# A change to a kernel

A Trainium2 kernel in Tile for eight cores. Each change is traced through the code before it is run; then its result is given, and at the end why.

## The inputs

From the reference program:

~~~python
D_MODEL = 1024
BATCH = 1
SEQ = 512
DEPTH = 2
N_HEADS = 16
HEAD_DIM = D_MODEL // N_HEADS
N_MIXERS = 2
GRID_W = 64
NA_ROWS = 8
NA_COLS = 16
DIL_GROUPS = ((128, 1), (512, 4), (2048, 16))
N_GROUPS = len(DIL_GROUPS)
BAND_BLOCK = 128
D_FF = -(-8 * D_MODEL // (3 * 256)) * 256
RMS_EPS = 1e-6
NEG_INF = -1e30
N_A_LAYERS = (DEPTH + 1) // 2
N_B_LAYERS = DEPTH // 2
kernel_name = "hybrid_natten_dilated_encoder"
_drawn_inputs = setup_float32
def setup_float32(seed: int = 0) -> dict:
    key = jax.random.key(0)
    ks = jax.random.split(key, 14)
    d = D_MODEL
    def w(k, shape, fan_in):
        return jax.random.normal(k, shape, jnp.float32) * fan_in ** -0.5
    def gain(k):
        return 1.0 + 0.02 * jax.random.normal(k, (DEPTH, d), jnp.float32)
    return {
        "x": jax.random.normal(ks[0], (BATCH, SEQ, d), jnp.float32),
        "norm_mix_pre": gain(ks[1]),
        "norm_mix_post": gain(ks[2]),
        "norm_ffn_pre": gain(ks[3]),
        "norm_ffn_post": gain(ks[4]),
        "na_w_qkv": w(ks[5], (N_A_LAYERS, d, 3 * d), d),
        "na_w_o": w(ks[6], (N_A_LAYERS, d, d), d),
        "na_rpb": 0.5 * jax.random.normal(ks[7], (N_A_LAYERS, N_HEADS, 2 * NA_ROWS - 1, 2 * NA_COLS - 1), jnp.float32),
        "dil_w_qkv": w(ks[8], (N_B_LAYERS, d, N_GROUPS * 3 * d), d),
        "dil_w_o": w(ks[9], (N_B_LAYERS, d, d), d),
        "ffn_w_gate": w(ks[10], (DEPTH, d, D_FF), d),
        "ffn_w_up": w(ks[11], (DEPTH, d, D_FF), d),
        "ffn_w_down": w(ks[12], (DEPTH, D_FF, d), D_FF),
    }
def setup_float32(seed=0):
    import zlib
    import numpy as np
    out = dict(_drawn_inputs(seed))
    spreads = {}
    factors = {'norm_ffn_post': 3.418}
    for name, (base, spread) in spreads.items():
        noise = np.random.default_rng([zlib.crc32(name.encode()), seed]).standard_normal(out[name].shape)
        drawn = base * np.exp(spread * noise) if base else spread * noise
        out[name] = __import__('jax').numpy.asarray(drawn.astype(out[name].dtype))
    for name, factor in factors.items():
        out[name] = (out[name] * factor).astype(out[name].dtype)
    return out
def setup_inputs():
    return {k: jnp.asarray(v).astype(jnp.bfloat16) for k, v in setup_float32(0).items()}
~~~

## The kernel

This version passes the check below. Parts that the changes do not touch are left out, as marked.

~~~python
from contextlib import ExitStack
import numpy as np
import ml_dtypes
from concourse import bass, mybir
import concourse.kernels.custom_comms.mesh as mesh
RG = [list(range(8))]
BF = mybir.dt.bfloat16
F32 = mybir.dt.float32
ALU = mybir.AluOpType
ACTF = mybir.ActivationFunctionType
NEG = -1e30
EPS = 1e-6
FF = 352
FT = (128, 128, 96)
WIN = ((0, 192), (64, 320), (192, 448), (320, 512))
def input_shard_spec():
    dev = ("core_a", "core_b", "hbm")
    return {
        "x": (None, dev, None),
        "na_rpb": (None, dev, None, None),
        "ffn_w_down": (None, dev, None),
        "ffn_w_gate": (None, None, dev),
        "ffn_w_up": (None, None, dev),
    }
def _l0_mask():
    q = np.arange(128)
    dc, out = q // 8, np.zeros((128, 3, 256), np.float32)
    dk = np.arange(256) // 8
    for j, b in enumerate((0, 1, 3)):
        c = 16 * b + dc
        cs = np.clip(c - 8, 0, 48)
        k = 16 * b - 8 + dk
        ok = (k[None, :] >= cs[:, None]) & (k[None, :] < cs[:, None] + 16)
        out[:, j] = np.where(ok, 0.0, NEG)
    return out.reshape(128, 768)
def _l1_dist():
    q = np.arange(128)[:, None]
    k = np.arange(256)[None, :] - 64
    d0 = np.abs(q - k)
    a = np.where(d0 <= 64, -d0, NEG)
    l = np.arange(128)
    d1 = np.abs(l[:, None] - l[None, :])
    b = np.where(d1 <= 64, -4.0 * d1, NEG)
    same = (l[:, None] % 4) == (l[None, :] % 4)
    c = np.where(same, -16.0 * np.abs(l[:, None] // 4 - l[None, :] // 4), NEG)
    return np.concatenate([a, b, c], axis=1).astype(np.float32)
def _perm_tables():
    nat = np.arange(512).reshape(4, 128)
    res = np.stack([4 * np.arange(128) + r for r in range(4)])
    E = np.zeros((128, 4, 128), np.float32)
    F = np.zeros((128, 4, 128), np.float32)
    me = np.zeros((128, 4, 4), np.float32)
    mf = np.zeros((128, 4, 4), np.float32)
    for r in range(4):
        for b in range(4):
            hit = (res[r][:, None] == nat[b][None, :]).astype(np.float32)
            E[:, r] = np.maximum(E[:, r], hit)
            F[:, b] = np.maximum(F[:, b], hit.T)
            me[:, r, b] = hit.max(1)
            mf[:, b, r] = hit.max(0)
    return np.concatenate([E.reshape(128, 512), F.reshape(128, 512), me.reshape(128, 16), mf.reshape(128, 16)], 1)
def kernel(tc, ins, outs):
    nc = tc.nc
    out = outs[0]
    bf16 = ml_dtypes.bfloat16
    ident_d = nc.inline_tensor(np.eye(128, dtype=bf16), name="c_ident")
    q_ = np.arange(128)
    flip_d = nc.inline_tensor(((15 - q_[:, None] // 8 == q_[None, :] // 8) & (q_[:, None] % 8 == q_[None, :] % 8)).astype(bf16), name="c_flip")
    mask_d = nc.inline_tensor(_l0_mask().astype(bf16), name="c_mask")
    dist_d = nc.inline_tensor(_l1_dist().astype(bf16), name="c_dist")
    perm_d = nc.inline_tensor(_perm_tables(), name="c_perm")
    slope_d = nc.inline_tensor((2.0 ** (-8.0 * np.arange(1, 17) / 16)).astype(np.float32).reshape(1, 16), name="c_slope")
    rscr = nc.dram_tensor("rscr", [2 * 15 * 48], BF)
    zero_d = nc.inline_tensor(np.zeros((30, 17), bf16), name="c_zero")
    def after(dma, gate):
        tc.add_manual_dep(dma.ins, gate.ins.name,
                          mybir.DependencyInfo(mybir.DependencyClass.Sync, mybir.DependencyReason.DATA), reason="pace")
    with ExitStack() as es:
        P1 = es.enter_context(tc.sbuf_pool(name="one", bufs=1))
        W = es.enter_context(tc.sbuf_pool(name="wts", bufs=1))
        A = es.enter_context(tc.sbuf_pool(name="act", bufs=2))
        PS = es.enter_context(tc.psum_pool(name="ps", bufs=1))
        def mm_ps(name="mm"):
            return PS.tile([128, 512], F32, name=name, tag="mm", bufs=3)
        def s_ps(name="s"):
            return PS.tile([128, 512], F32, name=name, tag="s", bufs=2)
        def t_ps(name="t"):
            return PS.tile([128, 512], BF, name=name, tag="t", bufs=2)
        def o_ps(name="o"):
            return PS.tile([128, 512], F32, name=name, tag="o", bufs=1)
        x0 = P1.tile([64, 1024], BF, name="x0")
        nc.sync.dma_start(out=x0[:], in_=ins["x"][0, :, :])
        graw0 = P1.tile([16, 128], BF, name="graw0")
        nc.scalar.dma_start(out=rscr[:].rearrange("(a h f) -> h a f", h=2, f=48)[:, :, 8:39], in_=ins["na_rpb"][0, :, :, :])
        pads = rscr[:].rearrange("(r f) -> r f", f=48)
        nc.gpsimd.dma_start(out=pads[:, 0:8], in_=zero_d[:, 0:8])
        nc.gpsimd.dma_start(out=pads[:, 39:48], in_=zero_d[:, 8:17])
        nc.scalar.dma_start(out=graw0[:], in_=ins["norm_mix_pre"][:, :].rearrange("l (k j) -> (l k) j", j=128))
        ident = P1.tile([128, 128], BF, name="ident")
        nc.scalar.dma_start(out=ident[:], in_=ident_d[:])
        pid = nc.sync.partition_id()
        wq0 = W.tile([128, 8, 384], BF, name="wq0")
        src = ins["na_w_qkv"][0, :, :].rearrange("(kt p) (t c) -> p kt t c", p=128, t=3)
        for t_ in range(3):
            nc.sync.dma_start(out=wq0[:, :, t_ * 128:(t_ + 1) * 128], in_=src[:, :, t_, bass.ds(pid * 128, 128)])
        flip = P1.tile([128, 128], BF, name="flip")
        raw = P1.tile([128, 8, 64], BF, name="raw")
        mask = P1.tile([128, 3, 256], BF, name="mask")
        dist = P1.tile([128, 512], BF, name="dist")
        perm = P1.tile([128, 1056], F32, name="perm")
        slope = P1.tile([128, 2], F32, name="slope")
        nc.sync.dma_start(out=flip[:], in_=flip_d[:])
        graw = P1.tile([48, 128], BF, name="graw")
        for n_, nm in enumerate(("norm_mix_post", "norm_ffn_pre", "norm_ffn_post")):
            nc.sync.dma_start(out=graw[n_ * 16:(n_ + 1) * 16, :], in_=ins[nm][:, :].rearrange("l (k j) -> (l k) j", j=128))
        nc.sync.dma_start(out=mask[:].rearrange("p a b -> p (a b)"), in_=mask_d[:])
        def load_l1_consts(gate):
            after(nc.sync.dma_start(out=dist[:], in_=dist_d[:]), gate)
            after(nc.sync.dma_start(out=perm[:], in_=perm_d[:]), gate)
            after(nc.sync.dma_start(out=slope[:], in_=slope_d[0:1, bass.ds(pid * 2, 2)].to_broadcast([128, 2])), gate)
        wo = [W.tile([128, 8, 1024], BF, name=f"wo{l}") for l in range(2)]
        wg = [W.tile([128, 8, FF], BF, name=f"wg{l}") for l in range(2)]
        wu = [W.tile([128, 8, FF], BF, name=f"wu{l}") for l in range(2)]
        wd = [W.tile([128, 3, 1024], BF, name=f"wd{l}") for l in range(2)]
        wq1 = W.tile([128, 8, 1152], BF, name="wq1")
        def load_wo(l, gate):
            v = ins[("na_w_o", "dil_w_o")[l]][0, :, :].rearrange("(kt p) n -> p kt n", p=128)
            for a in range(0, 8, 2):
                after(nc.sync.dma_start(out=wo[l][:, a:a + 2, :], in_=v[:, a:a + 2, :]), gate)
        def load_gu(l, gate):
            for w, nm in ((wg[l], "ffn_w_gate"), (wu[l], "ffn_w_up")):
                v = ins[nm][l, :, :].rearrange("(kt p) n -> p kt n", p=128)
                for a in range(0, 8, 4):
                    after(nc.sync.dma_start(out=w[:, a:a + 4, :], in_=v[:, a:a + 4, :]), gate)
        def load_wd(l, gate):
            after(nc.sync.dma_start(out=wd[l][:, 0:2, :], in_=ins["ffn_w_down"][l, 0:256, :].rearrange("(t p) n -> p t n", p=128)), gate)
            after(nc.sync.dma_start(out=wd[l][0:96, 2, :], in_=ins["ffn_w_down"][l, 256:352, :]), gate)
        def load_q1(ts, gate):
            v = ins["dil_w_qkv"][0, :, :].rearrange("(kt p) (t c) -> p kt t c", p=128, t=9)
            for t_ in ts:
                after(nc.sync.dma_start(out=wq1[:, :, t_ * 128:(t_ + 1) * 128], in_=v[:, :, t_, bass.ds(pid * 128, 128)]), gate)
        mhalf = P1.tile([128, 32], F32, name="mhalf")
        nc.vector.memset(mhalf[:], -0.5)
        ones = P1.tile([128, 128], BF, name="ones")
        nc.vector.memset(ones[:], 1.0 / 1024)
        nc.vector.memset(ones[:, 1:2], 2.0 / 1024)
        one32 = P1.tile([32, 128], F32, name="one32")
        nc.vector.memset(one32[:], 1.0)
        warm = P1.tile([128, 1], F32, name="warm")
        nc.scalar.activation(out=warm[:], in_=mhalf[:, 0:1], func=ACTF.Exp)
        junk = P1.tile([64, 512], BF, name="junk")
        junk2 = P1.tile([64, 512], BF, name="junk2")
        ss = P1.tile([64, 2], F32, name="ss0")
        nc.scalar.activation(out=junk[:], in_=x0[:, 0:512], func=ACTF.Square, accum_out=ss[:, 0:1])
        for i in range(8):
            tsrc = bass.AP(tensor=rscr, offset=(7 - i) * 96, ap=[[1, 16], [48, 16], [1, 32]])
            nc.scalar.dma_start(out=raw[i:128:8, :, :].rearrange("p a (h b) -> p (a h) b", h=2), in_=tsrc)
        nc.vector.tensor_tensor_reduce(out=junk2[:], in0=x0[:, 512:1024], in1=x0[:, 512:1024], scale=1.0, scalar=0.0,
                                       op0=ALU.mult, op1=ALU.add, accum_out=ss[:, 1:2])
        ms0 = P1.tile([64, 1], F32, name="ms0")
        nc.vector.tensor_tensor(out=ms0[:], in0=ss[:, 0:1], in1=ss[:, 1:2], op=ALU.add)
        nc.vector.tensor_scalar(out=ms0[:], in0=ms0[:], scalar1=1.0 / 1024, scalar2=EPS, op0=ALU.mult, op1=ALU.add)
        rs0 = P1.tile([64, 1], F32, name="rs0")
        nc.gpsimd.tensor_tensor(out=rs0[:], in0=ms0[:], in1=mhalf[0:64, 0:1], op=ALU.pow)
        h0 = P1.tile([64, 1024], BF, name="h0")
        nc.vector.tensor_scalar(out=h0[:], in0=x0[:], scalar1=rs0[:], scalar2=None, op0=ALU.mult)
        def gcol(kind, l):
            return gain[:, kind * 16 + l * 8:kind * 16 + l * 8 + 8].unsqueeze(2).to_broadcast([128, 8, 32])
        def k3(ap):
            return ap.rearrange("p (k t) -> p k t", k=8)
        def gather(mine, nm, c):
            ev = A.tile([128, 8, 256], BF, name="ev" + nm, tag=f"ev{c}", bufs=1)
            mesh.tile_mesh_allgather_device(tc, ev[:], mine[:].rearrange("p k t -> p (k t)"), "R p f -> S p R f",
                                            replica_groups=RG, stream=c)
            return ev[:].rearrange("p r (k t) -> p r k t", k=8)
        gps0 = t_ps("gps0")
        nc.tensor.transpose(gps0[:, 0:16], graw0[:], ident[0:16, 0:16])
        gain = P1.tile([128, 64], F32, name="gain")
# ... lines 179 to 183 left out
        for c in range(2):
            mine = A.tile([128, 8, 32], BF, name="mine0", tag=f"mine{c}", bufs=1)
# ... lines 186 to 192 left out
        for c in range(2):
            x_ = A.tile([128, 8, 32], F32, name="xT0", tag=f"x{c}")
# ... lines 195 to 197 left out
        for c in range(2):
            s_ = A.tile([32, 1], F32, name="Sx0", tag=f"sx{c}")
            nc.vector.tensor_copy(s_[:], ms0[c * 32:(c + 1) * 32, :])
            Sx.append(s_)
        bias0 = P1.tile([128, 2, 640], F32, name="bias0")
        bias1 = P1.tile([128, 2, 512], F32, name="bias1")
        Pw = [P1.tile([128, 256], BF, name=f"Pw{u}") for u in range(8)]
# ... lines 205 to 207 left out
        def tok_sum(ps, j, src, col):
            for k in range(8):
                nc.tensor.matmul(ps[0:32, j:j + 1], lhsT=src[:, k, :], rhs=ones[:, col:col + 1], start=(k == 0), stop=(k == 7))
        def inv_sqrt(ms, nm, c):
            rs = A.tile([32, 1], F32, name="rs" + nm, tag=f"rs{nm[0]}{c}")
            nc.gpsimd.tensor_tensor(out=rs[:], in0=ms, in1=mhalf[0:32, 0:1], op=ALU.pow)
            dg = A.tile([32, 32], F32, name="dg" + nm, tag=f"dg{nm[0]}{c}")
            nc.vector.tensor_scalar(out=dg[:], in0=ident[0:32, 0:32], scalar1=rs[:], scalar2=None, op0=ALU.mult)
            return rs, dg
        def spread(ps, j, dg):
            nc.tensor.matmul(ps[:, j:j + 32], lhsT=one32[:], rhs=dg[:], start=True, stop=True)
            return ps[:, j:j + 32].unsqueeze(1).to_broadcast([128, 8, 32])
        def act3(nm, c, dt, tag):
            return A.tile([128, 8, 32], dt, name=nm, tag=f"{tag}{c}", bufs=2 if tag == "x" else 1)
        def norms(y_gen, x, Sx, g1, g2, nm, c):
            y = yield from y_gen
            yg = act3("yg" + nm, c, F32, "yg")
            nc.vector.tensor_tensor(out=yg[:], in0=y, in1=g1, op=ALU.mult)
            sq = act3("sq" + nm, c, BF, "sq")
            nc.scalar.activation(out=sq[:], in_=y, func=ACTF.Square)
            p2 = act3("p2" + nm, c, BF, "p2")
            nc.scalar.activation(out=p2[:], in_=yg[:], func=ACTF.Square)
            p1 = act3("p1" + nm, c, BF, "p1")
            nc.vector.tensor_tensor(out=p1[:], in0=yg[:], in1=x[:], op=ALU.mult)
            yield
            ps = s_ps("st" + nm)
            tok_sum(ps, 0, sq, 0)
            tok_sum(ps, 1, p2, 0)
            tok_sum(ps, 2, p1, 1)
            ms = A.tile([32, 1], F32, name="ms" + nm, tag=f"ms{c}")
            nc.vector.tensor_scalar(out=ms[:], in0=ps[0:32, 0:1], scalar1=EPS, scalar2=None, op0=ALU.add)
            rs, dg = inv_sqrt(ms[:], "p" + nm, c)
            ab = A.tile([32, 2], F32, name="ab" + nm, tag=f"ab{c}")
            nc.vector.tensor_copy(ab[:], ps[0:32, 1:3])
            u = A.tile([32, 1], F32, name="u" + nm, tag=f"u{c}")
            nc.vector.scalar_tensor_tensor(out=u[:], in0=ab[:, 0:1], scalar=rs[:], in1=ab[:, 1:2], op0=ALU.mult, op1=ALU.add)
            v = A.tile([32, 1], F32, name="v" + nm, tag=f"sx{c}")
            nc.vector.scalar_tensor_tensor(out=v[:], in0=u[:], scalar=rs[:], in1=Sx[:], op0=ALU.mult, op1=ALU.add)
            nc.vector.tensor_scalar(out=v[:], in0=v[:], scalar1=EPS, scalar2=None, op0=ALU.max)
            yield
            rb = spread(ps, 32, dg)
            tt = act3("tt" + nm, c, F32, "tt")
            nc.vector.tensor_tensor(out=tt[:], in0=yg[:], in1=rb, op=ALU.mult)
            xn = act3("xn" + nm, c, F32, "x")
            nc.vector.tensor_tensor(out=xn[:], in0=tt[:], in1=x[:], op=ALU.add)
            xg = act3("xg" + nm, c, F32, "xg")
            nc.vector.tensor_tensor(out=xg[:], in0=xn[:], in1=g2, op=ALU.mult)
            rs2, dg2 = inv_sqrt(v[:], "q" + nm, c)
            yield
            rb2 = spread(ps, 64, dg2)
            mine = act3("mine" + nm, c, BF, "mine")
            nc.vector.tensor_tensor(out=mine[:], in0=xg[:], in1=rb2, op=ALU.mult)
            return xn, v, gather(mine, nm, c)
        class Steps:
            def __init__(self, gen):
                self.gen, self.out, self.done = gen, None, False
            def go(self, n=1):
                for _ in range(n):
                    if not self.done:
                        try:
                            next(self.gen)
                        except StopIteration as e:
                            self.out, self.done = e.value, True
                return self
            def end(self):
                while not self.done:
                    self.go()
                return self.out
        turn = [0]
        def evac(dst, src, scale=None, eng=None):
            if eng is None:
                turn[0] ^= 1
                eng = "a" if turn[0] else "v"
            if eng == "a":
                return nc.scalar.copy(dst, src) if scale is None else nc.scalar.activation(out=dst, in_=src, func=ACTF.Copy, scale=scale)
            if scale is None:
                return nc.vector.tensor_copy(dst, src)
            return nc.vector.tensor_scalar(out=dst, in0=src, scalar1=scale, scalar2=None, op0=ALU.mult)
        def partial_sum(c, nk, w_of, rhs_of, nm, eng=None):
            mine = A.tile([128, 8, 8, 32], BF, name="pm" + nm, tag=f"pm{c}", bufs=1)
# ... lines 288 to 296 left out
            rc = A.tile([128, 8, 256], BF, name="rc" + nm, tag=f"rc{c}", bufs=1)
            mesh.tile_mesh_alltoall_device(tc, rc[:], mine[:].rearrange("p r k t -> p r (k t)"), replica_groups=RG, stream=c)
            return rc
        def add_up(rc, nm):
            y = o_ps("y" + nm)
            for r in range(8):
                nc.tensor.matmul(y[:, 0:256], lhsT=ident[:], rhs=rc[:, r, :], start=(r == 0), stop=(r == 7))
            return k3(y[:, 0:256])
            yield
        def send_o(ob, nm, c):
            rc = A.tile([128, 8, 32], BF, name="ro" + nm, tag=f"ro{c}", bufs=1)
            mesh.tile_mesh_alltoall_device(tc, rc[:], ob[:], replica_groups=RG, stream=c)
            return rc
# ... lines 310 to 318 left out
        def softmax_unit(ps, W_, bias, negm, sm, u, pt):
            sn = A.tile([128, 256], F32, name="sn", tag="sn", bufs=3)
            nc.vector.tensor_tensor_reduce(out=sn[:, 0:W_], in0=ps, in1=bias, scale=-1.0, scalar=3e38,
                                           op0=ALU.add, op1=ALU.min, accum_out=negm[:, u:u + 1])
            nc.scalar.activation(out=pt, in_=sn[:, 0:W_], func=ACTF.Exp, scale=-1.0,
                                 bias=negm[:, u:u + 1], accum_out=sm[:, u:u + 1])
        def stats(nm):
            return (A.tile([128, 8], F32, name="negm" + nm, tag="negm" + nm), A.tile([128, 8], F32, name="sm" + nm, tag="sm" + nm))
        def turn_p(Ps, eng):
            tp = t_ps()
            for h in range(2):
                for z in range(2):
                    nc.tensor.transpose(tp[:, (h * 2 + z) * 128:(h * 2 + z + 1) * 128], Ps[h][:, z * 128:(z + 1) * 128], ident[:])
            pts = A.tile([128, 512], BF, name="pts", tag="pts", bufs=4)
            evac(pts[:], tp[:], None, eng)
            return pts
        def pv(pts, b, vz, O):
            for h in range(2):
                for z in range(2):
                    nc.tensor.matmul(O[:, b * 128 + h * 64:b * 128 + (h + 1) * 64], lhsT=pts[:, (h * 2 + z) * 128:(h * 2 + z + 1) * 128],
                                     rhs=vz(h, z), start=(z == 0), stop=(z == 1))
        def win_scores(qT, kT, b, bias, negm, sm):
            w0, w1 = WIN[b]
            o = 64 if b == 0 else 0
# ... lines 343 to 347 left out
        def win_v(V, b):
            def vz(h, z):
                v = (b + z) % 4
                return V[:, v * 128 + h * 64:v * 128 + (h + 1) * 64]
            return vz
        def scale_o(O, w, b, nm, n=1):
            os_ = A.tile([128, n * 128], BF, name="os" + nm, tag="os" + nm, bufs=4 // n)
            nc.vector.tensor_tensor(out=os_[:].rearrange("p (x d) -> p x d", d=64), in0=O[:, b * 128:(b + n) * 128].rearrange("p (x d) -> p x d", d=64),
                                    in1=w[:, b * 2:(b + n) * 2].unsqueeze(2).to_broadcast([128, 2 * n, 64]), op=ALU.mult)
            return os_
        def proj(ev, w, c0):
            ps = mm_ps()
            for k in range(8):
                i = nc.tensor.matmul(ps[:, 0:256].rearrange("p (r t) -> p r t", r=8), lhsT=w[:, k, c0:c0 + 128], rhs=ev[:, :, k, :],
                                     start=(k == 0), stop=(k == 7))
            return ps[:, 0:256], i
        def v_tiles(vt, parts, nm):
            tp = t_ps("vp" + nm)
            for (p0, p1, n, s0) in parts:
                nc.tensor.transpose(tp[p0:p1, n * 128:(n + 1) * 128], vt[:, s0:s0 + p1 - p0], ident[:])
            v = A.tile([128, 512], BF, name="V" + nm, tag="V" + nm, bufs=1)
            evac(v[:], tp[:], None, "v")
            return v
        WP = [(0, 64, 0, 448), (64, 128, 0, 0), (0, 128, 1, 64), (0, 128, 2, 192), (0, 128, 3, 320)]
        RP = [(0, 128, r, r * 128) for r in range(4)]
        def gate_up(ev, l, c, nm, hook=None):
            hf = A.tile([128, 3, 256], BF, name="hf" + nm, tag=f"hf{c}")
            for t_ in range(3):
                m = FT[t_]
                ps = mm_ps("gu")
                for z, w in enumerate((wg[l], wu[l])):
                    for k in range(8):
                        i = nc.tensor.matmul(ps[0:m, z * 256:(z + 1) * 256].rearrange("p (r t) -> p r t", r=8), lhsT=w[:, k, t_ * 128:t_ * 128 + m],
                                             rhs=ev[:, :, k, :], start=(k == 0), stop=(k == 7))
                    if hook:
                        hook(t_ * 2 + z, i)
                    if z == 0:
                        yield
                th = A.tile([128, 256], F32, name="th", tag="th")
                nc.scalar.activation(out=th[0:m, :], in_=ps[0:m, 0:256], func=ACTF.Tanh, scale=0.5)
                mt = A.tile([128, 256], F32, name="mt", tag="mt")
                nc.vector.scalar_tensor_tensor(out=mt[0:m, :], in0=th[0:m, :], scalar=1.0, in1=ps[0:m, 0:256], op0=ALU.add, op1=ALU.mult)
                nc.vector.scalar_tensor_tensor(out=hf[0:m, t_, :], in0=mt[0:m, :], scalar=0.5, in1=ps[0:m, 256:512], op0=ALU.mult, op1=ALU.mult)
                if t_ < 2:
                    yield
            return hf
        def down(hf, l, c, nm, eng=None):
            return partial_sum(c, 3, lambda t_, kt: wd[l][0:FT[t_], t_, kt * 128:(kt + 1) * 128], lambda t_: hf[0:FT[t_], t_, :], nm, eng)
        PEO = {mybir.EngineType.PE}
        qT = A.tile([128, 512], BF, name="qT0", tag="qT", bufs=1)
        kT = A.tile([128, 512], BF, name="kT0", tag="kT", bufs=1)
        vt = A.tile([128, 512], BF, name="vT0", tag="vT", bufs=1)
        negm, sm = stats("a")
        wgt = A.tile([128, 8], F32, name="wgt0", tag="wgt")
        def proj0(c, c0, dst, sc):
            ps, last = proj(evs[c], wq0, c0)
            evac(dst[:, c * 256:(c + 1) * 256].rearrange("p (t i) -> p t i", i=8), ps.rearrange("p (i t) -> p t i", i=8), sc)
            return last
        def b0(h, b):
            o, n = ((0, 192), (192, 256), (192, 256), (448, 192))[b]
            return bias0[:, h, o:o + n]
        def scores0(b):
            win_scores(qT, kT, b, b0, negm, sm)
        load_wo(0, gate0)
        load_gu(0, gate0)
        load_wd(0, gate0)
        with tc.manual_schedule(engines=PEO):
            proj0(0, 0, qT, 0.125)
            proj0(0, 128, kT, None)
            proj0(1, 0, qT, 0.125)
            rps = s_ps("rps")
            rmm = nc.tensor.matmul(rps[:], lhsT=flip[:], rhs=raw[:].rearrange("p h f -> p (h f)"), start=True, stop=True)
            for h in range(2):
                v = rps[:].rearrange("p (i h k) -> p h k i", i=8, h=2)[:, h]
                for j, (o, k0, k1) in enumerate(((0, 8, 32), (192, 0, 32), (448, 0, 24))):
                    nc.vector.tensor_tensor(
                        out=bias0[:, h, o:o + (k1 - k0) * 8].rearrange("p (k i) -> p k i", i=8),
                        in0=v[:, k0:k1, :],
                        in1=mask[:, j, k0 * 8:k1 * 8].rearrange("p (k i) -> p k i", i=8), op=ALU.add)
            proj0(1, 128, kT, None)
            scores0(0)
            proj0(0, 256, vt, None)
            scores0(1)
            proj0(1, 256, vt, None)
            scores0(2)
            V0 = v_tiles(vt, WP, "a")
            pt0 = turn_p([Pw[0], Pw[4]], "v")
            scores0(3)
# ... lines 436 to 439 left out
            def finish0(c):
# ... lines 441 to 445 left out
                ob = A.tile([128, 8, 32], BF, name="ob0", tag=f"ob{c}", bufs=1)
# ... lines 447 to 457 left out
        def block(ys, x, Sx, l, hook=None):
            na = Steps(norms(ys[0], x[0], Sx[0], gcol(1, l), gcol(2, l), f"p{l}0", 0))
            nb = Steps(norms(ys[1], x[1], Sx[1], gcol(1, l), gcol(2, l), f"p{l}1", 1))
            na.go(2)
            nb.go(2)
            na.go()
            na.go()
            nb.go()
            nb.go()
            na.end()
            ga = Steps(gate_up(na.out[2], l, 0, f"f{l}0", hook))
            nb.end()
            hfa = ga.end()
            gb = Steps(gate_up(nb.out[2], l, 1, f"f{l}1"))
            gb.go(2)
            rca = Steps(down(hfa, l, 0, f"d{l}0")).end()
            return na.out, nb.out, rca, gb
        def hook_wo(i):
            load_l1_consts(i)
            load_q1([0, 1], i)
# ... lines 478 to 484 left out
        with tc.manual_schedule(engines=PEO):
            oa, ob_, rca, gb = block((out_proj(ro[0], 0, o_ps("yo")), out_proj(ro[1], 0, mm_ps("yo"), hook_wo)), xT, Sx, 0, hook_gu)
            na = Steps(norms(add_up(rca, "q0"), oa[0], oa[1], gcol(3, 0), gcol(0, 1), "q0", 0))
            gb.go(3)
            na.go()
            hfb = gb.end()
            db = Steps(down(hfb, 0, 1, "d01"))
            na.go()
            db.go(2)
            na.go()
            db.go()
            na.end()
            rcb = db.end()
            nb = Steps(norms(add_up(rcb, "q1"), ob_[0], ob_[1], gcol(3, 0), gcol(0, 1), "q1", 1))
            x2a, Sx2a, eva = na.out
        q1 = [A.tile([128, 512], BF, name=f"q1{g}", tag=f"q1{g}", bufs=1) for g in range(3)]
        k1 = [A.tile([128, 512], BF, name=f"k1{g}", tag=f"k1{g}", bufs=1) for g in range(3)]
        vt1 = [A.tile([128, 512], BF, name=f"v1{g}", tag=f"v1{g}", bufs=1) for g in range(3)]
        V1 = []
        OA = o_ps("OA")
        nmA, smA = stats("p")
        nmB, smB = stats("B")
        PB = [A.tile([128, 256], BF, name="PB", tag=f"PB{u}", bufs=1) for u in range(8)]
        def b1(h, b):
            o, n = ((64, 192), (0, 256), (0, 256), (0, 192))[b]
            return bias1[:, h, o:o + n]
        def proj1(ev, c, g, z):
            dst, sc = ((q1[g], 0.125), (k1[g], None), (vt1[g], None))[z]
            ps, last = proj(ev, wq1, g * 384 + z * 128)
            if g == 0:
                evac(dst[:].rearrange("p (r c t) -> p c r t", c=2, t=32)[:, c], ps.rearrange("p (r t) -> p r t", r=8), sc)
            else:
                evac(dst[:].rearrange("p (s r c l) -> p c r l s", s=4, c=2, l=8)[:, c], ps.rearrange("p (r l s) -> p r l s", r=8, s=4), sc)
            return last
        order = [(0, 0), (0, 1), (1, 0), (1, 1), (2, 0), (2, 1), (0, 2), (1, 2), (2, 2)]
        def scores1(r):
            rs_ = slice(r * 128, (r + 1) * 128)
            for h in range(2):
                ps = s_ps("sB")
                hs = slice(h * 64, (h + 1) * 64)
                for g in (1, 2):
                    nc.tensor.matmul(ps[:, (g - 1) * 128:g * 128], lhsT=q1[g][hs, rs_], rhs=k1[g][hs, rs_], start=True, stop=True)
                softmax_unit(ps[:, 0:256], 256, bias1[:, h, 256:512], nmB, smB, r * 2 + h, PB[h * 4 + r][:])
        def vb(r):
            return lambda h, z: V1[z + 1][:, r * 128 + h * 64:r * 128 + (h + 1) * 64]
        with tc.manual_schedule(engines=PEO):
            for n, (g, z) in enumerate(order):
                if n in (2, 4, 6, 8):
                    nb.go()
                proj1(eva, 0, g, z)
            x2b, Sx2b, evb = nb.end()
            x2, Sx2 = (x2a, x2b), (Sx2a, Sx2b)
            ptA, ptB = [], []
            def scA(b):
                win_scores(q1[0], k1[0], b, b1, nmA, smA)
            def trA(b):
                ptA.append(turn_p([Pw[b], Pw[4 + b]], "v"))
            def trB(r, eng):
                ptB.append(turn_p([PB[r], PB[4 + r]], eng))
            gate = proj1(evb, 1, 0, 0)
            load_wo(1, gate)
            load_gu(1, gate)
            load_wd(1, gate)
            proj1(evb, 1, 0, 1)
            proj1(evb, 1, 0, 2)
            scA(0)
            proj1(evb, 1, 1, 0)
            scA(1)
            V1.append(v_tiles(vt1[0], WP, "d0"))
            proj1(evb, 1, 1, 1)
            trA(0)
            scA(2)
            pv(ptA[0], 0, win_v(V1[0], 0), OA)
            proj1(evb, 1, 2, 0)
            trA(1)
            scA(3)
            pv(ptA[1], 1, win_v(V1[0], 1), OA)
            proj1(evb, 1, 2, 1)
            trA(2)
            pv(ptA[2], 2, win_v(V1[0], 2), OA)
            scores1(0)
            proj1(evb, 1, 1, 2)
            trA(3)
            pv(ptA[3], 3, win_v(V1[0], 3), OA)
            scores1(1)
            proj1(evb, 1, 2, 2)
            scores1(2)
            trB(0, "v")
            V1.append(v_tiles(vt1[1], RP, "d1"))
            scores1(3)
            V1.append(v_tiles(vt1[2], RP, "d2"))
            trB(1, "v")
            OB = mm_ps("OB")
            pv(ptB[0], 0, vb(0), OB)
            trB(2, "a")
            pv(ptB[1], 1, vb(1), OB)
            pv(ptB[2], 2, vb(2), OB)
        def permute(stat_n, stat_s, mat0, msk0, nm):
            X = A.tile([128, 4, 4, 4], F32, name="X" + nm, tag="X" + nm)
            for j, st in ((0, stat_n), (2, stat_s)):
                nc.vector.tensor_tensor(
                    out=X[:, :, :, j:j + 2],
                    in0=st[:].rearrange("p (a h) -> p a h", h=2).unsqueeze(2).to_broadcast([128, 4, 4, 2]),
                    in1=perm[:, msk0:msk0 + 16].rearrange("p (a b) -> p a b", a=4).unsqueeze(3).to_broadcast([128, 4, 4, 2]), op=ALU.mult)
            ps = s_ps("pm" + nm)
            for a in range(4):
                nc.tensor.matmul(ps[:, 0:16], lhsT=perm[:, mat0 + a * 128:mat0 + (a + 1) * 128], rhs=X[:, a].rearrange("p b j -> p (b j)"),
                                 start=(a == 0), stop=(a == 3))
            return ps
        def weights(own_n, own_s, ps, nm):
            o = ps[:, 0:16].rearrange("p (b j) -> p b j", j=4)
            d = A.tile([128, 8], F32, name="dl" + nm, tag="dl" + nm)
            nc.vector.tensor_tensor(out=d[:].rearrange("p (h b) -> p h b", h=2), in0=own_n[:].rearrange("p (b h) -> p b h", h=2), in1=o[:, :, 0:2], op=ALU.subtract)
            e = A.tile([128, 8], F32, name="el" + nm, tag="el" + nm)
            nc.scalar.activation(out=e[:], in_=d[:], func=ACTF.Exp)
            z = A.tile([128, 8], F32, name="zl" + nm, tag="zl" + nm)
            nc.vector.tensor_tensor(out=z[:].rearrange("p (h b) -> p h b", h=2), in0=e[:].rearrange("p (b h) -> p b h", h=2), in1=o[:, :, 2:4], op=ALU.mult)
            nc.vector.tensor_tensor(out=z[:], in0=z[:], in1=own_s[:], op=ALU.add)
            w = A.tile([128, 8], F32, name="wl" + nm, tag="wl" + nm)
            nc.vector.reciprocal(w[:], z[:])
            return w
        with tc.manual_schedule(engines=PEO):
            psB = permute(nmA, smA, 512, 1040, "B")
            wB = weights(nmB, smB, psB, "B")
            trB(3, "a")
            psA = permute(nmB, smB, 0, 1024, "A")
            pv(ptB[3], 3, vb(3), OB)
            wA = weights(nmA, smA, psA, "A")
            oT = mm_ps("oT1")
            for r in range(0, 4, 2):
                os_ = scale_o(OB, wB, r, "q", 2)
                for z in range(2):
                    nc.tensor.matmul(oT[:].rearrange("p (l r) -> p r l", r=4)[:, r + z], lhsT=os_[:, z * 128:(z + 1) * 128], rhs=ident[:], start=(r + z == 0), stop=False, skip_group_check=True)
            for b in range(0, 4, 2):
                os_ = scale_o(OA, wA, b, "p", 2)
                for z in range(2):
                    nc.tensor.matmul(oT[:, (b + z) * 128:(b + z + 1) * 128], lhsT=os_[:, z * 128:(z + 1) * 128], rhs=ident[:], start=False, stop=(b + z == 3), skip_group_check=True)
        ro = []
        for c in range(2):
            ob = A.tile([128, 8, 32], BF, name="ob1", tag=f"ob{c}", bufs=1)
            evac(ob[:], oT[:].rearrange("p (r c t) -> p c r t", c=2, t=32)[:, c])
            ro.append(send_o(ob, f"b{c}", c))
        def last_norm(y_gen, x, c):
            y = yield from y_gen
            sq = act3("sqz", c, BF, "sq")
            nc.scalar.activation(out=sq[:], in_=y, func=ACTF.Square)
            yg = act3("ygz", c, F32, "yg")
            nc.vector.tensor_tensor(out=yg[:], in0=y, in1=gcol(3, 1), op=ALU.mult)
            yield
            ps = s_ps("stz")
            tok_sum(ps, 0, sq, 0)
            ms = A.tile([32, 1], F32, name="msz", tag=f"ms{c}")
            nc.vector.tensor_scalar(out=ms[:], in0=ps[0:32, 0:1], scalar1=EPS, scalar2=None, op0=ALU.add)
            rs, dg = inv_sqrt(ms[:], "pz", c)
            yield
            rb = spread(ps, 32, dg)
            tt = act3("ttz", c, F32, "tt")
            nc.vector.tensor_tensor(out=tt[:], in0=yg[:], in1=rb, op=ALU.mult)
            x4 = A.tile([128, 2, 128], BF, name="x4", tag=f"xb{c}")
            nc.vector.tensor_tensor(out=x4[:].rearrange("p j (t g) -> p g j t", g=4), in0=tt[:].rearrange("p (g j) t -> p g j t", j=2),
                                    in1=x[:].rearrange("p (g j) t -> p g j t", j=2), op=ALU.add)
            yield
            tp = t_ps("tz")
            for j in range(2):
                nc.tensor.transpose(tp[:, j * 128:(j + 1) * 128], x4[:, j, :], ident[:])
            fin = A.tile([128, 256], BF, name="fin", tag=f"fin{c}", bufs=1)
            evac(fin[:], tp[:, 0:256], None, "v")
            evo = A.tile([128, 8, 256], BF, name="evo", tag=f"ev{c}", bufs=1)
            mesh.tile_mesh_allgather_device(tc, evo[:], fin[:], "R p f -> S p R f", replica_groups=RG, stream=c)
            dst = out[0, :, :].rearrange("(r c t) (g f) -> c (t g) r f", r=8, c=2, g=4)[c]
            for z in range(2):
                (nc.sync if z else nc.scalar).dma_start(out=dst[:, z * 4:(z + 1) * 4, :], in_=evo[:, z * 4:(z + 1) * 4, :])
        with tc.manual_schedule(engines=PEO):
            oa, ob_, rca, gb = block((out_proj(ro[0], 1, o_ps("yo")), out_proj(ro[1], 1, mm_ps("yo"))), x2, Sx2, 1)
            na = Steps(last_norm(add_up(rca, "z0"), oa[0], 0))
            gb.go(3)
            na.go()
            hfb = gb.end()
            db = Steps(down(hfb, 1, 1, "d11"))
            na.go()
            rcb = db.end()
            na.go()
            nb = Steps(last_norm(add_up(rcb, "z1"), ob_[0], 1))
            nb.go()
            na.end()
            nb.end()
~~~

## The check

Each version is built for the chip and then run in the instruction-level simulator with its race detector on. The run must end, and the outputs must be finite and agree with the reference within bounds. A version can fail by a data race, a semaphore race, a deadlock, NaN or inf, wrong values, a read of memory that it has not written, or a refusal by the build. The simulator fills memory that was never written with NaN and refuses most reads of bytes that still belong to an earlier tile. Tile gives a tile its slot at its first write; tiles of one tag take their slots in the order in which the code first writes them, while other ready work may be reordered; a deadlock over slots is found when the kernel is built. The race detector takes semaphore waits and drains, with what follows from them, as order. Queue order serves between TensorE's matmuls and transposes, except in the row-tile case below; on another engine it does not order a compute instruction's write after an earlier compute instruction's read, whatever the distance. It also counts as data races, when nothing orders them, two engines on one PSUM bank and 32-partition quadrant, reads included; two matmuls from different row tiles of one tiling mode into one bank and quadrant; and two Pool instructions in which different Q7 cores both read or both write the same 16 partitions, the cores being counted from each operand's start partition. A wait on an engine's compute instruction covers its earlier compute instructions. Most reads of SBUF or PSUM bytes last written under another tensor's name are refused, padding included.

## Change 1, to the kernel above

~~~diff
--- before.py
+++ after.py
@@ -65,7 +65,8 @@
     bf16 = ml_dtypes.bfloat16
     ident_d = nc.inline_tensor(np.eye(128, dtype=bf16), name="c_ident")
     q_ = np.arange(128)
-    flip_d = nc.inline_tensor(((15 - q_[:, None] // 8 == q_[None, :] // 8) & (q_[:, None] % 8 == q_[None, :] % 8)).astype(bf16), name="c_flip")
+    sel = (np.arange(16)[:, None, None] == 15 - q_[None, None, :] // 8) & (np.arange(8)[None, :, None] == q_[None, None, :] % 8)
+    sel_d = nc.inline_tensor(sel.reshape(16, 1024).astype(bf16), name="c_sel")
     mask_d = nc.inline_tensor(_l0_mask().astype(bf16), name="c_mask")
     dist_d = nc.inline_tensor(_l1_dist().astype(bf16), name="c_dist")
     perm_d = nc.inline_tensor(_perm_tables(), name="c_perm")
@@ -93,8 +94,8 @@
         graw0 = P1.tile([16, 128], BF, name="graw0")
         nc.scalar.dma_start(out=rscr[:].rearrange("(a h f) -> h a f", h=2, f=48)[:, :, 8:39], in_=ins["na_rpb"][0, :, :, :])
         pads = rscr[:].rearrange("(r f) -> r f", f=48)
-        nc.gpsimd.dma_start(out=pads[:, 0:8], in_=zero_d[:, 0:8])
-        nc.gpsimd.dma_start(out=pads[:, 39:48], in_=zero_d[:, 8:17])
+        nc.sync.dma_start(out=pads[:, 0:8], in_=zero_d[:, 0:8])
+        nc.sync.dma_start(out=pads[:, 39:48], in_=zero_d[:, 8:17])
         nc.scalar.dma_start(out=graw0[:], in_=ins["norm_mix_pre"][:, :].rearrange("l (k j) -> (l k) j", j=128))
         ident = P1.tile([128, 128], BF, name="ident")
         nc.scalar.dma_start(out=ident[:], in_=ident_d[:])
@@ -103,13 +104,14 @@
         src = ins["na_w_qkv"][0, :, :].rearrange("(kt p) (t c) -> p kt t c", p=128, t=3)
         for t_ in range(3):
             nc.sync.dma_start(out=wq0[:, :, t_ * 128:(t_ + 1) * 128], in_=src[:, :, t_, bass.ds(pid * 128, 128)])
-        flip = P1.tile([128, 128], BF, name="flip")
-        raw = P1.tile([128, 8, 64], BF, name="raw")
+        sel = P1.tile([16, 1024], BF, name="sel")
+        nc.scalar.dma_start(out=sel[:], in_=sel_d[:])
+        raw = P1.tile([16, 960], BF, name="raw")
+        nc.sync.dma_start(out=raw[:].rearrange("p (r k) -> p r k", k=32), in_=bass.AP(tensor=rscr, offset=0, ap=[[1, 16], [48, 30], [1, 32]]))
         mask = P1.tile([128, 3, 256], BF, name="mask")
         dist = P1.tile([128, 512], BF, name="dist")
         perm = P1.tile([128, 1056], F32, name="perm")
         slope = P1.tile([128, 2], F32, name="slope")
-        nc.sync.dma_start(out=flip[:], in_=flip_d[:])
         graw = P1.tile([48, 128], BF, name="graw")
         for n_, nm in enumerate(("norm_mix_post", "norm_ffn_pre", "norm_ffn_post")):
             nc.sync.dma_start(out=graw[n_ * 16:(n_ + 1) * 16, :], in_=ins[nm][:, :].rearrange("l (k j) -> (l k) j", j=128))
@@ -152,9 +154,6 @@
         junk2 = P1.tile([64, 512], BF, name="junk2")
         ss = P1.tile([64, 2], F32, name="ss0")
         nc.scalar.activation(out=junk[:], in_=x0[:, 0:512], func=ACTF.Square, accum_out=ss[:, 0:1])
-        for i in range(8):
-            tsrc = bass.AP(tensor=rscr, offset=(7 - i) * 96, ap=[[1, 16], [48, 16], [1, 32]])
-            nc.scalar.dma_start(out=raw[i:128:8, :, :].rearrange("p a (h b) -> p (a h) b", h=2), in_=tsrc)
         nc.vector.tensor_tensor_reduce(out=junk2[:], in0=x0[:, 512:1024], in1=x0[:, 512:1024], scale=1.0, scalar=0.0,
                                        op0=ALU.mult, op1=ALU.add, accum_out=ss[:, 1:2])
         ms0 = P1.tile([64, 1], F32, name="ms0")
@@ -214,9 +213,10 @@
             dg = A.tile([32, 32], F32, name="dg" + nm, tag=f"dg{nm[0]}{c}")
             nc.vector.tensor_scalar(out=dg[:], in0=ident[0:32, 0:32], scalar1=rs[:], scalar2=None, op0=ALU.mult)
             return rs, dg
-        def spread(ps, j, dg):
-            nc.tensor.matmul(ps[:, j:j + 32], lhsT=one32[:], rhs=dg[:], start=True, stop=True)
-            return ps[:, j:j + 32].unsqueeze(1).to_broadcast([128, 8, 32])
+        def spread(dg):
+            ps = PS.tile([128, 256], F32, name="rb", tag="t", bufs=2)
+            nc.tensor.matmul(ps[:, 0:32], lhsT=one32[:], rhs=dg[:], start=True, stop=True)
+            return ps[:, 0:32].unsqueeze(1).to_broadcast([128, 8, 32])
         def act3(nm, c, dt, tag):
             return A.tile([128, 8, 32], dt, name=nm, tag=f"{tag}{c}", bufs=2 if tag == "x" else 1)
         def norms(y_gen, x, Sx, g1, g2, nm, c):
@@ -244,17 +244,17 @@
             v = A.tile([32, 1], F32, name="v" + nm, tag=f"sx{c}")
             nc.vector.scalar_tensor_tensor(out=v[:], in0=u[:], scalar=rs[:], in1=Sx[:], op0=ALU.mult, op1=ALU.add)
             nc.vector.tensor_scalar(out=v[:], in0=v[:], scalar1=EPS, scalar2=None, op0=ALU.max)
+            rs2, dg2 = inv_sqrt(v[:], "q" + nm, c)
             yield
-            rb = spread(ps, 32, dg)
+            rb = spread(dg)
             tt = act3("tt" + nm, c, F32, "tt")
             nc.vector.tensor_tensor(out=tt[:], in0=yg[:], in1=rb, op=ALU.mult)
             xn = act3("xn" + nm, c, F32, "x")
             nc.vector.tensor_tensor(out=xn[:], in0=tt[:], in1=x[:], op=ALU.add)
             xg = act3("xg" + nm, c, F32, "xg")
             nc.vector.tensor_tensor(out=xg[:], in0=xn[:], in1=g2, op=ALU.mult)
-            rs2, dg2 = inv_sqrt(v[:], "q" + nm, c)
             yield
-            rb2 = spread(ps, 64, dg2)
+            rb2 = spread(dg2)
             mine = act3("mine" + nm, c, BF, "mine")
             nc.vector.tensor_tensor(out=mine[:], in0=xg[:], in1=rb2, op=ALU.mult)
             return xn, v, gather(mine, nm, c)
@@ -412,11 +412,9 @@
         load_gu(0, gate0)
         load_wd(0, gate0)
         with tc.manual_schedule(engines=PEO):
-            proj0(0, 0, qT, 0.125)
-            proj0(0, 128, kT, None)
-            proj0(1, 0, qT, 0.125)
             rps = s_ps("rps")
-            rmm = nc.tensor.matmul(rps[:], lhsT=flip[:], rhs=raw[:].rearrange("p h f -> p (h f)"), start=True, stop=True)
+            for i in range(8):
+                nc.tensor.matmul(rps[:], lhsT=sel[:, i * 128:(i + 1) * 128], rhs=raw[:, (7 - i) * 64:(7 - i) * 64 + 512], start=(i == 0), stop=(i == 7))
             for h in range(2):
                 v = rps[:].rearrange("p (i h k) -> p h k i", i=8, h=2)[:, h]
                 for j, (o, k0, k1) in enumerate(((0, 8, 32), (192, 0, 32), (448, 0, 24))):
@@ -424,6 +422,9 @@
                         out=bias0[:, h, o:o + (k1 - k0) * 8].rearrange("p (k i) -> p k i", i=8),
                         in0=v[:, k0:k1, :],
                         in1=mask[:, j, k0 * 8:k1 * 8].rearrange("p (k i) -> p k i", i=8), op=ALU.add)
+            proj0(0, 0, qT, 0.125)
+            proj0(0, 128, kT, None)
+            proj0(1, 0, qT, 0.125)
             proj0(1, 128, kT, None)
             scores0(0)
             proj0(0, 256, vt, None)
@@ -463,9 +464,9 @@
             na.go()
             na.go()
             nb.go()
-            nb.go()
             na.end()
             ga = Steps(gate_up(na.out[2], l, 0, f"f{l}0", hook))
+            nb.go()
             nb.end()
             hfa = ga.end()
             gb = Steps(gate_up(nb.out[2], l, 1, f"f{l}1"))
@@ -488,9 +489,9 @@
             gb.go(3)
             na.go()
             hfb = gb.end()
-            db = Steps(down(hfb, 0, 1, "d01"))
-            na.go()
-            db.go(2)
+            db = Steps(down(hfb, 0, 1, "d01", "a"))
+            na.go()
+            db.go()
             na.go()
             db.go()
             na.end()
@@ -508,13 +509,13 @@
         def b1(h, b):
             o, n = ((64, 192), (0, 256), (0, 256), (0, 192))[b]
             return bias1[:, h, o:o + n]
-        def proj1(ev, c, g, z):
+        def proj1(ev, c, g, z, eng=None):
             dst, sc = ((q1[g], 0.125), (k1[g], None), (vt1[g], None))[z]
             ps, last = proj(ev, wq1, g * 384 + z * 128)
             if g == 0:
-                evac(dst[:].rearrange("p (r c t) -> p c r t", c=2, t=32)[:, c], ps.rearrange("p (r t) -> p r t", r=8), sc)
+                evac(dst[:].rearrange("p (r c t) -> p c r t", c=2, t=32)[:, c], ps.rearrange("p (r t) -> p r t", r=8), sc, eng)
             else:
-                evac(dst[:].rearrange("p (s r c l) -> p c r l s", s=4, c=2, l=8)[:, c], ps.rearrange("p (r l s) -> p r l s", r=8, s=4), sc)
+                evac(dst[:].rearrange("p (s r c l) -> p c r l s", s=4, c=2, l=8)[:, c], ps.rearrange("p (r l s) -> p r l s", r=8, s=4), sc, eng)
             return last
         order = [(0, 0), (0, 1), (1, 0), (1, 1), (2, 0), (2, 1), (0, 2), (1, 2), (2, 2)]
         def scores1(r):
@@ -527,11 +528,33 @@
                 softmax_unit(ps[:, 0:256], 256, bias1[:, h, 256:512], nmB, smB, r * 2 + h, PB[h * 4 + r][:])
         def vb(r):
             return lambda h, z: V1[z + 1][:, r * 128 + h * 64:r * 128 + (h + 1) * 64]
+        def permute(stat_n, stat_s, mat0, msk0, nm):
+            X = A.tile([128, 4, 4, 4], F32, name="X" + nm, tag="X" + nm)
+            for j, st in ((0, stat_n), (2, stat_s)):
+                nc.vector.tensor_tensor(
+                    out=X[:, :, :, j:j + 2],
+                    in0=st[:].rearrange("p (a h) -> p a h", h=2).unsqueeze(2).to_broadcast([128, 4, 4, 2]),
+                    in1=perm[:, msk0:msk0 + 16].rearrange("p (a b) -> p a b", a=4).unsqueeze(3).to_broadcast([128, 4, 4, 2]), op=ALU.mult)
+            ps = s_ps("pm" + nm)
+            for a in range(4):
+                nc.tensor.matmul(ps[:, 0:16], lhsT=perm[:, mat0 + a * 128:mat0 + (a + 1) * 128], rhs=X[:, a].rearrange("p b j -> p (b j)"),
+                                 start=(a == 0), stop=(a == 3))
+            return ps
+        def weights(own_n, own_s, ps, nm, w, half):
+            o = ps[:, half * 8:half * 8 + 8].rearrange("p (b j) -> p b j", j=4)
+            hs = slice(half * 4, half * 4 + 4)
+            d, e, z = (A.tile([128, 4], F32, name=x + nm, tag=x + nm) for x in ("dl", "el", "zl"))
+            p3 = lambda ap: ap.rearrange("p (b h) -> p b h", h=2)
+            nc.vector.tensor_tensor(out=p3(d[:]), in0=p3(own_n[:, hs]), in1=o[:, :, 0:2], op=ALU.subtract)
+            nc.scalar.activation(out=e[:], in_=d[:], func=ACTF.Exp)
+            nc.vector.tensor_tensor(out=p3(z[:]), in0=p3(e[:]), in1=o[:, :, 2:4], op=ALU.mult)
+            nc.vector.tensor_tensor(out=z[:], in0=z[:], in1=own_s[:, hs], op=ALU.add)
+            nc.vector.reciprocal(w[:, hs], z[:])
         with tc.manual_schedule(engines=PEO):
             for n, (g, z) in enumerate(order):
-                if n in (2, 4, 6, 8):
+                if n in (2, 4, 6, 7):
                     nb.go()
-                proj1(eva, 0, g, z)
+                proj1(eva, 0, g, z, "a" if n > 1 else None)
             x2b, Sx2b, evb = nb.end()
             x2, Sx2 = (x2a, x2b), (Sx2a, Sx2b)
             ptA, ptB = [], []
@@ -546,75 +569,56 @@
             load_gu(1, gate)
             load_wd(1, gate)
             proj1(evb, 1, 0, 1)
-            proj1(evb, 1, 0, 2)
             scA(0)
-            proj1(evb, 1, 1, 0)
+            proj1(evb, 1, 0, 2, "a")
             scA(1)
+            proj1(evb, 1, 1, 0, "a")
             V1.append(v_tiles(vt1[0], WP, "d0"))
-            proj1(evb, 1, 1, 1)
+            scA(2)
             trA(0)
-            scA(2)
+            proj1(evb, 1, 1, 1, "a")
+            scA(3)
+            trA(1)
             pv(ptA[0], 0, win_v(V1[0], 0), OA)
-            proj1(evb, 1, 2, 0)
-            trA(1)
-            scA(3)
+            proj1(evb, 1, 2, 0, "a")
+            trA(2)
             pv(ptA[1], 1, win_v(V1[0], 1), OA)
-            proj1(evb, 1, 2, 1)
-            trA(2)
+            proj1(evb, 1, 2, 1, "a")
+            trA(3)
             pv(ptA[2], 2, win_v(V1[0], 2), OA)
+            proj1(evb, 1, 1, 2, "v")
             scores1(0)
-            proj1(evb, 1, 1, 2)
-            trA(3)
             pv(ptA[3], 3, win_v(V1[0], 3), OA)
+            psB = permute(nmA, smA, 512, 1040, "B")
+            proj1(evb, 1, 2, 2, "v")
             scores1(1)
-            proj1(evb, 1, 2, 2)
+            V1.append(v_tiles(vt1[1], RP, "d1"))
+            trB(0, "v")
             scores1(2)
-            trB(0, "v")
-            V1.append(v_tiles(vt1[1], RP, "d1"))
-            scores1(3)
             V1.append(v_tiles(vt1[2], RP, "d2"))
             trB(1, "v")
+            scores1(3)
             OB = mm_ps("OB")
+            wB = A.tile([128, 8], F32, name="wlB", tag="wlB")
             pv(ptB[0], 0, vb(0), OB)
-            trB(2, "a")
+            weights(nmB, smB, psB, "B", wB, 0)
             pv(ptB[1], 1, vb(1), OB)
-            pv(ptB[2], 2, vb(2), OB)
-        def permute(stat_n, stat_s, mat0, msk0, nm):
-            X = A.tile([128, 4, 4, 4], F32, name="X" + nm, tag="X" + nm)
-            for j, st in ((0, stat_n), (2, stat_s)):
-                nc.vector.tensor_tensor(
-                    out=X[:, :, :, j:j + 2],
-                    in0=st[:].rearrange("p (a h) -> p a h", h=2).unsqueeze(2).to_broadcast([128, 4, 4, 2]),
-                    in1=perm[:, msk0:msk0 + 16].rearrange("p (a b) -> p a b", a=4).unsqueeze(3).to_broadcast([128, 4, 4, 2]), op=ALU.mult)
-            ps = s_ps("pm" + nm)
-            for a in range(4):
-                nc.tensor.matmul(ps[:, 0:16], lhsT=perm[:, mat0 + a * 128:mat0 + (a + 1) * 128], rhs=X[:, a].rearrange("p b j -> p (b j)"),
-                                 start=(a == 0), stop=(a == 3))
-            return ps
-        def weights(own_n, own_s, ps, nm):
-            o = ps[:, 0:16].rearrange("p (b j) -> p b j", j=4)
-            d = A.tile([128, 8], F32, name="dl" + nm, tag="dl" + nm)
-            nc.vector.tensor_tensor(out=d[:].rearrange("p (h b) -> p h b", h=2), in0=own_n[:].rearrange("p (b h) -> p b h", h=2), in1=o[:, :, 0:2], op=ALU.subtract)
-            e = A.tile([128, 8], F32, name="el" + nm, tag="el" + nm)
-            nc.scalar.activation(out=e[:], in_=d[:], func=ACTF.Exp)
-            z = A.tile([128, 8], F32, name="zl" + nm, tag="zl" + nm)
-            nc.vector.tensor_tensor(out=z[:].rearrange("p (h b) -> p h b", h=2), in0=e[:].rearrange("p (b h) -> p b h", h=2), in1=o[:, :, 2:4], op=ALU.mult)
-            nc.vector.tensor_tensor(out=z[:], in0=z[:], in1=own_s[:], op=ALU.add)
-            w = A.tile([128, 8], F32, name="wl" + nm, tag="wl" + nm)
-            nc.vector.reciprocal(w[:], z[:])
-            return w
-        with tc.manual_schedule(engines=PEO):
-            psB = permute(nmA, smA, 512, 1040, "B")
-            wB = weights(nmB, smB, psB, "B")
-            trB(3, "a")
-            psA = permute(nmB, smB, 0, 1024, "A")
-            pv(ptB[3], 3, vb(3), OB)
-            wA = weights(nmA, smA, psA, "A")
             oT = mm_ps("oT1")
-            for r in range(0, 4, 2):
+            def merge_res(r):
                 os_ = scale_o(OB, wB, r, "q", 2)
                 for z in range(2):
                     nc.tensor.matmul(oT[:].rearrange("p (l r) -> p r l", r=4)[:, r + z], lhsT=os_[:, z * 128:(z + 1) * 128], rhs=ident[:], start=(r + z == 0), stop=False, skip_group_check=True)
+            trB(2, "v")
+            merge_res(0)
+            trB(3, "a")
+            psA = permute(nmB, smB, 0, 1024, "A")
+            pv(ptB[2], 2, vb(2), OB)
+            pv(ptB[3], 3, vb(3), OB)
+            wA = A.tile([128, 8], F32, name="wlA", tag="wlA")
+            weights(nmB, smB, psB, "B", wB, 1)
+            weights(nmA, smA, psA, "A", wA, 0)
+            weights(nmA, smA, psA, "A", wA, 1)
+            merge_res(2)
             for b in range(0, 4, 2):
                 os_ = scale_o(OA, wA, b, "p", 2)
                 for z in range(2):
@@ -637,7 +641,7 @@
             nc.vector.tensor_scalar(out=ms[:], in0=ps[0:32, 0:1], scalar1=EPS, scalar2=None, op0=ALU.add)
             rs, dg = inv_sqrt(ms[:], "pz", c)
             yield
-            rb = spread(ps, 32, dg)
+            rb = spread(dg)
             tt = act3("ttz", c, F32, "tt")
             nc.vector.tensor_tensor(out=tt[:], in0=yg[:], in1=rb, op=ALU.mult)
             x4 = A.tile([128, 2, 128], BF, name="x4", tag=f"xb{c}")
@@ -664,7 +668,5 @@
             na.go()
             rcb = db.end()
             na.go()
-            nb = Steps(last_norm(add_up(rcb, "z1"), ob_[0], 1))
-            nb.go()
             na.end()
-            nb.end()
+            Steps(last_norm(add_up(rcb, "z1"), ob_[0], 1)).end()
~~~

### Trace

**Step 1. Hunks in order.**
- `flip_d` [128,128] becomes `sel_d` [16,1024] bf16.
- The pad DMAs into `rscr` move from gpsimd to sync.
- `flip` and `raw` [128,8,64] become `sel` [16,1024] and `raw` [16,960]. One sync DMA fills `raw`, and the eight scalar DMAs go.
- `spread` takes its own PSUM tile, tag "t", instead of columns of the "s" tile.
- `norms`: `inv_sqrt(v…)` moves one stage earlier.
- `rps`: eight K=16 matmuls replace one and come before the `proj0` matmuls.
- `block`: one `nb.go()` moves after `na.end()`.
- `down(…, "a")`, with one `db.go` fewer; `proj1` gains `eng`.
- `permute` moves up; `weights` works by halves into a given `w`.
- Layer 1 attention is reordered: `psB` (tag "s") lives longer, and `merge_res(0)` runs before the last `pv` calls.
- `last_norm` uses the new `spread`; its second instance runs last.

**Step 2. Bias gather.** Before: partition i+8d of `raw` held `rscr[(7-i)*96 + d + 48*j + k]`, and flip took d = 15-q//8, i = q%8. Now `raw[d, r*32+k] = rscr[d+48r+k]`, and matmul i selects d = 15-q//8 for rows with q%8 = i, with rhs from column (7-i)*64. Column j*32+k gives r = 2(7-i)+j, so the address is d+96(7-i)+48j+k, the same. At i=0 the slice is 448:960; at i=3, 256:768; at i=7, 0:512. All fit 960. The highest DRAM index is 15+48*29+31 = 1438, below 1440. The first matmul starts the group and seven add; each output row has one nonzero product.

**Step 3. Is every byte of `rscr` written before that read?** Columns 0:8 and 39:48 come from the pads and 8:39 from `na_rpb`. All three precede the read in code. The old read on the scalar queue already depended on a gpsimd write to the same tensor, so Tile tracks it; the semaphore waits carry the order, not the queue. `sel` is filled by its own DMA. The K=16 operands both start at partition 0.

**Step 4. `rmm`.** Its assignment goes. No printed line uses it; the left-out lines cannot be checked for it.

**Step 5. `spread`.** The tile is 256 fp32, 1 KiB, within one bank. The tags hold 3+2+2+1 = 8 banks, as before. TensorE writes 32 columns with start and stop both set, and VectorE reads only those 32. Two "t" slots suffice: `rb` is released by the `tt` read, `rb2` by the `mine` read. In `last_norm`, `rb` precedes `tp`, and neither waits on a later one. GpSimd in `inv_sqrt` touches SBUF only.

**Step 6. `norms` and the generators.** `rs2` needs only `v`, which is complete one line above. `dgq` and `dgp` are separate tags. In `block`, creating `ga` runs nothing, so `nb.go(); nb.end()` simply follows `na.end()`. In the projection loop, `nb.go` at n = 2, 4, 6, 7 covers the three yields and the return; `nb.end()` then returns the stored value. `add_up` for z1 takes the one "o" bank after z0's readers, which precede it.

**Step 7. Are operands ready in the new order?** `scA(0)` follows both core halves of q1[0] and k1[0]. `v_tiles(vt1[0])` follows `proj1(evb,1,0,2)`. `scores1(0)` follows (1,0), (1,1), (2,0), (2,1). d1 follows (1,2); d2 follows (2,2). `V1` fills as d0, d1, d2, matching `V1[z+1]`. `psB` follows all four `scA`. "pts" has four slots: `ptA[0]` is consumed before `trB(0)`, and each later need follows its `pv` on TensorE.

**Step 8. Does `psB` deadlock the two "s" slots?** `scores1(0)` fills both. `psB` takes one when its softmax has read it and holds it to `weights(…, "B", wB, 1)`. The six tiles of `scores1(1..3)` and then `psA` share the other. Each release needs only the softmax read on VectorE, with no need of `psB`. Strict rotation would lock, because `weights` half 1 needs nmB from `scores1(3)`; but slots come from a free pool, so the idle one circulates. No cycle.

**Step 9. Halves.** Half 0 reads `psB` columns 0:8, nmB 0:4 (r = 0, 1) and writes `wB[:,0:4]`. `scale_o(OB, wB, 0, "q", 2)` reads exactly those. Half 1 precedes `merge_res(2)`; both `wA` halves precede their use. The flat order b, h is the old one.

**Step 10. Can VectorE read `OB` while TensorE writes it?** `merge_res(0)` reads columns 0:256; `pv(ptB[2])` later writes 256:384 in the same bank. That would be a bank conflict, but Tile serializes two engines on one bank of a tensor, so `pv` waits for the read. Its start flag clears written-bits over the bank, not data, as the PSUM page of the Trainium skill says, and the earlier groups are complete. `oT`: the first matmul of `merge_res(0)` starts; nothing else starts in that bank, so later columns overwrite and then add across the two groups.

**Step 11. Space.** Growth is 896 for `raw` and 1792 for `sel` against `flip`: 2688 bytes per partition. Weights are 92160. Pool "one", padded to 32 bytes, is 29600+2688 = 32288. The printed "act" tags sum to 87744: ev 8192, pm and rc 16384, norm tiles and x 13312, q1/k1/v1 9216, hf 6144, small tiles 1728, the rest 32768. The total is 212192, against about 208 KiB = 212992: 800 left. A layer 0 `scale_o` in left-out lines would take 1024 under a tag of its own, so the full total cannot be formed. The printed lines fit.

**Step 12. Weighing.** No printed line gives a fault. The riskiest new access is the read of `OB` in `merge_res(0)` before `pv(ptB[2])`; the dependency on the `scale_o` read closes it. The long-lived `psB` is closed by the free slot. SBUF space is the remaining doubt, since a refusal by the build would come before anything else. The forecast is a pass, with that reserve.

Verdict before the run: it passes the check (chance of passing: 62 in 100).

### Result

The version was refused by the build.

~~~text
ValueError: Not enough space for pool "act" with 86.6875 kb per partition, max_allocated=0 in MemoryType.SB. There was 86.3125 kb per partition left
Pool allocated at kernel.py:96
~~~

## Trying a fix

The message gives pool "act" a need of 86.6875 KiB per partition, 88768 bytes, against 86.3125 KiB left, 88384: it is 384 bytes short. Step 11 counted 87744 for the printed "act" tags; the other 1024 are likely the layer 0 `scale_o` output that it left open. The change did not enlarge "act". It enlarged pool "one", allocated earlier: `sel` takes 2048 bytes where `flip` took 256, and `raw` 1920 where it took 1024, so 2688 fewer bytes remain. A repair has to free at least 384 bytes. `junk2` occupies 1024 in "one" only to hold products whose sum is wanted. They can go into the right half of `h0`, not yet written then. This keeps the eight matmuls and their operands as the change made them.

~~~diff
--- before.py
+++ after.py
@@ -152,8 +152,8 @@
         nc.scalar.activation(out=warm[:], in_=mhalf[:, 0:1], func=ACTF.Exp)
         junk = P1.tile([64, 512], BF, name="junk")
-        junk2 = P1.tile([64, 512], BF, name="junk2")
+        h0 = P1.tile([64, 1024], BF, name="h0")
         ss = P1.tile([64, 2], F32, name="ss0")
         nc.scalar.activation(out=junk[:], in_=x0[:, 0:512], func=ACTF.Square, accum_out=ss[:, 0:1])
-        nc.vector.tensor_tensor_reduce(out=junk2[:], in0=x0[:, 512:1024], in1=x0[:, 512:1024], scale=1.0, scalar=0.0,
+        nc.vector.tensor_tensor_reduce(out=h0[:, 512:1024], in0=x0[:, 512:1024], in1=x0[:, 512:1024], scale=1.0, scalar=0.0,
                                        op0=ALU.mult, op1=ALU.add, accum_out=ss[:, 1:2])
         ms0 = P1.tile([64, 1], F32, name="ms0")
@@ -162,5 +162,4 @@
         rs0 = P1.tile([64, 1], F32, name="rs0")
         nc.gpsimd.tensor_tensor(out=rs0[:], in0=ms0[:], in1=mhalf[0:64, 0:1], op=ALU.pow)
-        h0 = P1.tile([64, 1024], BF, name="h0")
         nc.vector.tensor_scalar(out=h0[:], in0=x0[:], scalar1=rs0[:], scalar2=None, op0=ALU.mult)
         def gcol(kind, l):
~~~

Pool "one" shrinks by 1024 bytes, so 384 short becomes 640 spare. The final write of all of `h0` already depends on the reduction through `ss`, `ms0` and `rs0`, and both writes are on VectorE, so the products are replaced before any use. A left-out line that names `junk2` would break, which is unlikely. The larger risk is a fault that the refusal hid, in the slots around `psB` or in the reordered layer 1 attention; the trace found none. Chance of passing: 82 in 100.

The patched version passed the check.

The run confirms that 1024 bytes freed in pool "one" are enough; the patched version was not run on a chip. The patch cures the shortage and gives up no part of the change and no overlap that the printed lines show. The source of the other 1024 bytes, and the absence of `junk2` from the left-out lines, were guesses; the pass supports the second. `junk` could likewise go into `h0[:, 0:512]`, which was not tried.

## Why change 1 failed

An SBUF tile reserves its bytes per partition on all 128 partitions, however few it names, so going from 128 rows to 16 saves nothing and only the row's width counts. The pools share one budget of bytes per partition. Before the change 2304 bytes were spare, fewer than the 2688 that pool "one" then gained. Pool "act" was equally large before the change: `dl`, `el` and `zl` shrink, but padding restores their 32 bytes.

On a chip. The build refuses this version, so no program exists and nothing reaches a chip.

The trace in hindsight. Step 11 stopped short of the answer. Its printed sums recount correctly. It named the deciding item, "A layer 0 `scale_o` in left-out lines would take 1024 under a tag of its own", saw only 800 bytes left, and closed with "The printed lines fit". That sentence is true but does not settle whether the whole pool fits.

The printed code made that item likely. `wgt` is allocated with no printed reader, and `scale_o` has a default `n=1` that no printed call uses, since all of them pass 2. With `bufs=4 // n`, that default costs 4 × 256 = 1024 bytes, which is exactly what the message's figure for "act" exceeds the printed sum by.

The limit was also taken as a round 212992. The message implies 88384 + 92160 + 32288 = 212832, a difference of 160 bytes that the printed lines do not explain; it does not decide the case, since 1024 alone exceeds 800. The forecast of a pass in step 12 is what was false: it left space as a mere reserve although the doubtful item was larger than the margin. The patched version passed, so the faults that steps 8 and 10 weighed and ruled out did not appear behind the refusal.

To carry over. When a change adds or widens an SBUF tile, count its bytes per partition in full, however few partitions it names. Where the printed sum leaves less room than a likely unprinted caller of a printed helper needs, forecast a refusal for space.
